# A change to a kernel

A Trainium2 kernel in raw Bass. Each change is traced through the code before it is run; then its result is given, and at the end why.

## The inputs

From the reference program:

~~~python
D_MODEL = 1024
BATCH = 1
SEQ = 256
DEPTH = 2
N_EVEN = (DEPTH + 1) // 2
N_ODD = DEPTH // 2
N_Q_HEADS = 8
N_KV_HEADS = 2
HEAD_DIM = 64
Q_GROUP = N_Q_HEADS // N_KV_HEADS
WINDOW = 128
ATTN_BLOCK = 128
ALIBI_MAX = 8.0
CONV_WIDTH_B = D_MODEL // 2
CONV_GROUPS_B = 8
CONV_K_B = 3
Q_DIM = N_Q_HEADS * HEAD_DIM
KV_DIM = N_KV_HEADS * HEAD_DIM
EVEN_IN = Q_DIM + 2 * KV_DIM + 3 * CONV_WIDTH_B
EVEN_MIX = Q_DIM + CONV_WIDTH_B
EVEN_SPLITS = (Q_DIM, Q_DIM + KV_DIM, Q_DIM + 2 * KV_DIM, Q_DIM + 2 * KV_DIM + CONV_WIDTH_B, Q_DIM + 2 * KV_DIM + 2 * CONV_WIDTH_B)
LRU_WIDTH = D_MODEL
LRU_HEADS = 8
LRU_HEAD_DIM = LRU_WIDTH // LRU_HEADS
CONV_K_C = 4
LRU_C = 8.0
D_FF = (D_MODEL * 7) // 2
N_EXPERTS = 8
TOP_K = 2
MOE_BLOCK = 128
NORM_EPS = 1e-6
NEG_INF = -1e30
ROPE_THETA = 10000.0
Q_BLOCK = 128
BIG = 1e9
NSA_HEADS = 8
NSA_KV_GROUPS = 2
NSA_HEADS_PER_GROUP = NSA_HEADS // NSA_KV_GROUPS
CMP_BLOCK = 32
CMP_STRIDE = 16
CMP_HIDDEN = 256
SLC_BLOCK = 64
SLC_TOPK = 16
def setup_inputs(seed=0):
    out = dict(first_inputs(seed))
    for name, value in second_inputs(seed + 1).items():
        if name != "x":
            out[name + "_2"] = value
    return out
def setup_inputs(seed=0):
    import zlib
    import numpy as np
    out = dict(_drawn_inputs(seed))
    spreads = {}
    factors = {'hy_q_gain': 6.118,
     'hy_k_gain': 2.854,
     'rg_gate_a_b': 50.456,
     'rg_gate_x_b': 28.748,
     'cmp_pos_k_2': 32.298,
     'cmp_pos_v_2': 3.238,
     'diff_lk1_2': 5.555,
     'diff_lk2_2': 8.0,
     'sgu_norm_2': 7.964,
     'b_merge_2': 8.0,
     'hy_sinks': 8.0,
     'diff_subln_2': 2.954}
    for name, (base, spread) in spreads.items():
        noise = np.random.default_rng([zlib.crc32(name.encode()), seed]).standard_normal(out[name].shape)
        drawn = base * np.exp(spread * noise) if base else spread * noise
        out[name] = __import__('jax').numpy.asarray(drawn.astype(out[name].dtype))
    for name, factor in factors.items():
        out[name] = (out[name] * factor).astype(out[name].dtype)
    return out
~~~

## The kernel

This version passes the check below. Parts that the changes do not touch are left out, as marked.

~~~python
import math
from contextlib import ExitStack
import numpy as np
import concourse.bass as bass
from concourse import mybir
F32 = mybir.dt.float32
I32 = mybir.dt.int32
U32 = mybir.dt.uint32
ACT = mybir.ActivationFunctionType
ALU = mybir.AluOpType
AX = mybir.AxisListType
P = 128
D = 1024
KT = D // P
T = 256
TT_ = T // P
HD = 64
EPS = 1e-6
# ... lines 19 to 21 left out
COLS = 256
NEXP = 8
NCMP = 15
CAP = 96
STEPS_1 = 3584 // COLS
STEPS_2 = 2816 // COLS
# ... lines 28 to 37 stand in the diff
RG_ORDER = ["x0", "x1", "x2", "g0", "g1", "x3", "g2", "g3", "y0", "g4", "g5", "y1", "g6", "g7", "y2", "y3"]
def job_starts(layers):
    act = [("params_a", 1), ("hy_in", 7), ("params_b", 1), ("hy_heads", 3), ("hy_probs", 6 + 2), ("hy_attn", 2),
           ("rg_mix", 4 + 4 + 8), ("moe_scatter", NEXP)]
    dve = [("norm0", 4), ("hy_pv", 4), ("hy_out", 4), ("norm1", 4), ("norm2", 4), ("rg_out", 4),
# ... lines 43 to 52 stand in the diff
    for jobs in (act, dve):
# ... lines 54 to 72 left out
def fused_two_blocks(nc, ins, out):
    L2 = ins["w_in_2"].shape[0]
    JOB = job_starts(L2)
    SLOT = slot_starts(L2)
    with ExitStack() as ctx:
# ... lines 78 to 80 left out
        def sem(name):
            if name not in sems:
                sems[name] = ctx.enter_context(nc.semaphore(name))
            return sems[name]
        X = sb("x_res", [P, TT_, D])
        hT = sb("h_feat", [P, KT, T])
        ring = sb("weight_ring", [P, SLOTS, SLOTW])
        PJ = sb("proj", [P, 7680])
        ST = sb("stage", [P, 5120])
        TT = sb("heads_feat", [P, 6144])
        SG = sb("merge_gates", [P, 6144])
        GT = sb("gelu_tmp", [P, 2048])
        SC = sb("scores", [P, 2, 4, T])
        PT = sb("probs_feat", [P, 2, 1024])
        ident = sb("ident", [P, P])
        causal = sb("causal", [P, T])
# ... lines 97 to 130 left out
        tri = PJ[:, 3328:3328 + P]
# ... lines 132 to 142 left out
        THS = GT[:, 0:8 * CAP].rearrange("p (a n) -> p a n", a=2)
        AAS = GT[:, 1024:1024 + 8 * CAP].rearrange("p (a n) -> p a n", a=2)
        AA = GT[:, 1024:2048].rearrange("p (a n) -> p a n", a=2)
# ... lines 146 to 154 stand in the diff
        BM = SG[:, 0:2048].rearrange("p (h s) -> p h s", h=8)
        RY = PJ[:, 0:2048].rearrange("p (n t) -> p n t", t=T)
# ... lines 157 to 192 left out
        vms = small[:, 292:300].rearrange("p (t h) -> p t h", t=2)
        vrs = small[:, 300:308].rearrange("p (t h) -> p t h", t=2)
# ... lines 195 to 209 left out
        def col(name, i):
            return COL[:, at[name] + i:at[name] + i + 1]
        def half(name, i):
            return HCOL[:, at[name] + i:at[name] + i + 1]
# ... lines 214 to 217 left out
        sgn_row = BR[:, 904:1416]
# ... lines 219 to 224 stand in the diff
            pv_full += [n + 4 + 6 + u + 1 for u in range(12)]
# ... lines 226 to 228 left out
        def fill_slot(l, c):
            first = FILL["blocks"]
            return SLOT[f"fill_a{l}"] + c if c < first else SLOT[f"fill_b{l}"] + c - first
        def w_slot(q):
            return ring[:, q % SLOTS, :]
        def chunk(w, c0, n=COLS):
            return w.rearrange("(k p) n -> p k n", p=P)[:, :, bass.ds(c0, n)]
# ... lines 236 to 243 left out
        def _(sp):
            def load(q, src, shape=None, ecount=None):
                if ecount is not None or q >= SLOTS:
                    sp.wait_ge(sem("slots_used"), q - SLOTS + 1 + (0 if ecount is None else ecount))
                dst = w_slot(q)
                if shape is not None:
                    dst = dst.rearrange("p (k n) -> p k n", k=shape)
                sp.dma_start(dst, src).then_inc(sem(f"slot_in{q % SLOTS}"), 16)
# ... lines 252 to 306 left out
                sp.wait_ge(sem("slots_used"), SLOT["in0"])
# ... lines 308 to 331 left out
            sp.wait_ge(sem("slots_used"), SLOT["ffn0"] + 1)
            for a, n in enumerate(("rg_gate_a_w", "rg_gate_x_w")):
                sp.dma_start(RGW[:, a, :, :], ins[n][0].rearrange("h i j -> i h j")).then_inc(sem("rg_gates_in"), 16)
# ... lines 335 to 344 left out
            for l in range(L2):
                columns(f"in{l}", ins["w_in_2"][l], [COLS * c for c in range(5)] + [1304 + COLS * c for c in range(6)])
                def fills(cs):
                    for c in cs:
                        load(fill_slot(l, c), chunk(ins["w_in_2"][l], 1304 + COLS * (6 + c)) if c < N_Z else
                             chunk(ins["w_merge_2"][l], COLS * (c - N_Z)), KT)
                fills(range(FILL["blocks"]))
                for i, w in enumerate((ins["cmp_k_w1_2"][l], ins["cmp_v_w1_2"][l])):
# ... lines 353 to 362 stand in the diff
                sp.wait_ge(sem("y_ready"), t + 1)
# ... lines 364 to 366 left out
        def _(pool):
# ... lines 368 to 400 left out
            def power(out_, in_, name):
                pool.wait_ge(sem("ms_ready"), powers[0] + 1)
                powers[0] += 1
                shape = list(in_.shape)
                pool.tensor_tensor(out_, in_, mhalf[:, 0:in_.free_size()] if len(shape) == 2 else
                                   mhalf[:, 0:in_.free_size()].rearrange("p (a b) -> p a b", a=shape[1]),
                                   ALU.pow).then_inc(sem("rstd_ready"), 1)
# ... lines 408 to 452 left out
        def _(pe):
            n_act, n_dve, n_slot = [0], [0], [0]
            def act_job(emit, slot_job=False):
                n = n_act[0]
                if n >= 2:
                    pe.wait_ge(sem("act_drained"), n - 1)
                emit(ps[:, n % 2, :]).then_inc(sem("slots_used" if slot_job else "act_full"), 1)
                n_act[0] += 1
            def dve_job(emit, slot_job=False):
                n = n_dve[0]
                if n >= 2:
                    pe.wait_ge(sem("dve_drained"), n - 1)
                emit(ps[:, 2 + n % 2, :]).then_inc(sem("slots_used" if slot_job else "dve_full"), 1)
                n_dve[0] += 1
# ... lines 467 to 471 left out
            def transposed(src, kin=P, width=P):
                def emit(bank):
                    for m in range(2):
                        for t in range(TT_):
                            mm = pe.transpose(bank[0:width, m * T + t * P:m * T + t * P + kin], src(m, t),
                                              ident[0:kin, 0:kin])
                    return mm
                return emit
# ... lines 480 to 483 left out
            def token_major(lhs, w, n=COLS, kt=KT):
                def emit(bank):
                    for t in range(TT_):
                        for k in range(kt):
                            mm = (paired if n < P else pe.matmul)(bank[:, t * n:(t + 1) * n], lhs(k, t), w[:, k, :],
                                                                  start=(k == 0), stop=(k == kt - 1))
                    return mm
                return emit
            def feature_major(w, rhs, kt=KT, m0=0):
                def emit(bank):
                    for m in range(2):
                        for k in range(kt):
                            mm = pe.matmul(bank[:, m * T:(m + 1) * T], w[:, k, m0 + m * P:m0 + (m + 1) * P], rhs(k),
                                           start=(k == 0), stop=(k == kt - 1))
                    return mm
                return emit
# ... lines 500 to 509 left out
                pe.wait_ge(sem("dve_drained"), JOB[f"norm{i}_end"])
            def h_part(i, k):
                if k % 2 == 0:
                    pe.wait_ge(sem("dve_drained"), JOB[f"norm{i}"] + k // 2 + 1)
# ... lines 514 to 541 left out
                    mm.then_inc(sem("slots_used" + over), 1)
# ... lines 543 to 551 left out
                mm.then_inc(sem("slots_used" + over), 1)
# ... lines 553 to 556 left out
                pe.wait_ge(sem("act_drained"), n_act[0])
# ... lines 558 to 578 left out
                pe.wait_ge(sem("act_drained"), n_act[0])
                pe.wait_ge(sem("dve_drained"), n_dve[0])
# ... lines 581 to 594 left out
                            mm.then_inc(sem("slots_used"), 1)
# ... lines 596 to 607 left out
                        mm.then_inc(sem("slots_used"), 1)
# ... lines 609 to 667 left out
            units = [0]
            def attention(q_of, k_of, v_of, dv, kinds, between=None):
                u0 = units[0]
                todo = [(kd, t, g) for kd in range(kinds) for t in range(TT_) for g in range(2)]
                def scores(i):
                    kd, t, g = todo[i]
# ... lines 674 to 677 left out
                    for i_ in range(4):
                        h = HEAD_AT[4 * g + i_]
                        mm = pe.matmul(ps[:, 4 + 2 * (u % 2) + i_ // 2, (i_ % 2) * T:(i_ % 2) * T + nk],
# ... lines 681 to 692 stand in the diff
                            for m in range(4):
                                h, s = (m, 0) if t == 0 else (2 * j + m // 2, m % 2)
                                mm = pe.transpose(bank[:, m * P:(m + 1) * P], SC[:, u % 2, h, s * P:(s + 1) * P],
                                                  ident[:, :])
# ... lines 697 to 702 stand in the diff
                    def emit(bank, kd=kd, t=t, g=g, u=u):
# ... lines 704 to 727 left out
            pe.wait_ge(sem("act_drained"), JOB["hy_heads_end"])
# ... lines 729 to 734 left out
            pe.wait_ge(sem("dve_drained"), JOB["hy_pv_end"])
            for j in range(2):
                act_job(transposed(lambda m, t: OS[:, t, (2 * j + m) * P:(2 * j + m + 1) * P]))
            pe.wait_ge(sem("act_drained"), JOB["hy_attn_end"])
# ... lines 739 to 755 left out
                def emit(bank, h=h):
                    pe.matmul(bank[:, 0:T], RGW[:, 0, h, :], RC[:, h, :], start=True, stop=True)
                    return pe.matmul(bank[:, T:2 * T], RGW[:, 1, h, :], RC[:, h, :], start=True, stop=True)
                act_job(emit)
            def z_part(c):
                def part(k, t):
                    if c == 0 and t == 0:
                        pe.wait_ge(sem("rg_z_ready"), k + 1)
                    return TTv[:, k, t * P:(t + 1) * P]
                return part
# ... lines 766 to 793 left out
                def turned(bank):
                    for t in range(TT_):
                        mm = pe.transpose(bank[0:CAP, t * P:(t + 1) * P], SELG[:, t, e, :], ident[:, :])
                    return mm
# ... lines 798 to 803 left out
            for l in range(L2):
# ... lines 805 to 810 left out
                filled = [0]
                def fill(count):
                    for _ in range(count):
                        assert n_slot[0] == fill_slot(l, filled[0])
                        w = slot().rearrange("p (k n) -> p k n", k=KT)
                        act_job(token_major(h_tok, w) if filled[0] < N_Z else feature_major(w, h_all), True)
                        filled[0] += 1
# ... lines 818 to 831 left out
                def emit(bank):
                    for k in range(8):
                        for j in range(4):
                            mm = pe.matmul(bank[32 * j:32 * j + 32, 0:COLS],
                                           BT[:, j // 2, 8 * (j % 2) + k, :, :].rearrange("p g n -> p (g n)"),
                                           ws[j][:, k, :], start=(k == 0), stop=(k == 7))
                            if k == 7 and j < 3:
                                mm.then_inc(sem("slots_used"), 1)
                    return mm
                act_job(emit, True)
                pe.wait_ge(sem("act_drained"), JOB[f"cmp_raw{l}_end"])
                pe.wait_ge(sem("cmp_sum_ready"), 1)
                def emit(bank):
                    for m in range(2):
                        mm = pe.matmul(bank[:, m * 64:(m + 1) * 64], CR[:, m * P:(m + 1) * P], cmp_sum[:, :],
                                       start=True, stop=True)
# ... lines 848 to 853 stand in the diff
                        mm = pe.matmul(bank[:, 0:30], w2k[:, m, :, :].rearrange("p a d -> p (a d)"), hid[:, 0, m, :],
                                       start=(m == 0), stop=(m == 1))
                    return mm
                act_job(emit)
                def emit(bank):
                    for g in range(2):
                        for m in range(2):
                            mm = pe.matmul(bank[:, g * HD:(g + 1) * HD], hidv[:, m, g, :, :].rearrange("p a b -> p (a b)"),
# ... lines 862 to 868 stand in the diff
                            for i in range(4):
# ... lines 870 to 882 left out
                pe.wait_ge(sem("act_drained"), JOB[f"cmp_probs{l}_end"])
                for t in range(TT_):
                    def emit(bank):
                        for g in range(2):
                            mm = pe.matmul(bank[:, g * T:(g + 1) * T], PT[:, 0, (t * 2 + g) * P:(t * 2 + g + 1) * P],
                                           VB[:, g, :, :].rearrange("p a d -> p (a d)"), start=True, stop=True)
# ... lines 889 to 909 stand in the diff
                def kf(kd, h):
                    i = 12 + h // 2 if kd == 2 else (16, 18)[kd] + h // 4
                    return TTv[half_of(h), i, :]
                def vf(kd, h, s):
                    if kd == 2:
# ... lines 915 to 935 stand in the diff
        @block.scalar
        def _(act):
            n_job = [0]
            n_full = [0]
            def drain(move, q=None):
                n = n_job[0]
                if q is None:
                    n_full[0] += 1
                    act.wait_ge(sem("act_full"), n_full[0])
                else:
                    act.wait_ge(sem("slots_used"), q + 1)
                move(ps[:, n % 2, :]).then_inc(sem("act_drained"), 1)
                n_job[0] += 1
            def copy(out_, in_):
                return act.activation(out_, in_, ACT.Copy)
# ... lines 951 to 966 left out
                act.wait_ge(sem("slots_used" + over), q + 1)
# ... lines 968 to 1001 left out
                    act.wait_ge(sem("slots_used"), q0 + MOE_SLOTS + es)
# ... lines 1003 to 1017 left out
            units = [0]
            def attention(kinds, sinks=False, between=None):
                u0 = units[0]
                todo = [(kd, t, g) for kd in range(kinds) for t in range(TT_) for g in range(2)]
                def exps(i):
                    kd, t, g = todo[i]
# ... lines 1024 to 1032 left out
                exps(0)
# ... lines 1034 to 1046 stand in the diff
            norm("x_in", 32)
            load_rows(act, col_b, P, rows_b, "params_b_in")
            drain(lambda bank: copy(COL[:, 0:na], bank[:, 0:na]))
            def hy_in(i):
                c = HY_ORDER[i]
                if i < 3:
                    drain(lambda bank: copy(QKV[:, :, c * COLS:(c + 1) * COLS],
                                            bank.rearrange("p (t n) -> p t n", t=2)), SLOT["hy_in"] + i)
                else:
                    drain(lambda bank: copy(HYC[:, 2 * (c - 3):2 * (c - 3) + 2, :],
# ... lines 1057 to 1059 left out
            drain(lambda bank: copy(COL[:, P:P + nb], bank[:, 0:nb]))
            act.wait_ge(sem("act_drained"), JOB["params_b_end"])
            act.activation(HCOL[:, 0:na], COL[:, 0:na], ACT.Copy, scale=0.5).then_inc(sem("half_cols"), 1)
            act.activation(HCOL[:, P:P + nb], COL[:, P:P + nb], ACT.Copy, scale=0.5).then_inc(sem("half_cols"), 1)
            act.wait_ge(sem("half_cols"), 2)
            for j in range(3):
                drain(lambda bank: copy(TTv[:, 2 * j:2 * j + 2, :], bank.rearrange("p (m n) -> p m n", m=2)))
# ... lines 1067 to 1096 left out
                act.wait_ge(sem("act_drained"), n_job[0])
# ... lines 1098 to 1123 left out
            for l in range(L2):
# ... lines 1125 to 1133 left out
                act.dma_start(sgn_row, ins["sgu_norm_2"][l].partition_broadcast(P)).then_inc(sem("small_w_in"), 16)
# ... lines 1135 to 1137 left out
                act.dma_start(w2v[:, :, :], ins["cmp_v_w2_2"][l].rearrange("(m p) d -> p m d", p=P)).then_inc(
                    sem("small_w_in"), 16)
                def inputs(c, q):
                    drain(lambda bank: copy(PJ2[:, :, c * COLS:(c + 1) * COLS],
                                            bank.rearrange("p (t n) -> p t n", t=2)), q)
                for c in range(11):
                    inputs(c, SLOT[f"in{l}"] + c)
                drain(lambda bank: act.activation(GA[:, :, :], bank[:, 0:48].rearrange("p (t n) -> p t n", t=2),
                                                  ACT.Tanh, scale=0.5))
                filled = [0]
                def fill(count):
                    for _ in range(count):
                        c = filled[0] - N_Z
                        def move(bank):
                            for m in range(2):
                                x = act.activation(SGv[:, 2 * c + m, :], bank[:, m * T:(m + 1) * T], ACT.Tanh,
# ... lines 1154 to 1166 stand in the diff
                    v = bank[:, 0:2 * 64].rearrange("p (m i g n) -> p m i g n", m=2, i=2, g=2)
                    for i in range(2):
                        x = copy(hid[:, i, :, :].rearrange("p m (g n) -> p m g n", g=2), v[:, :, i, :, 0:NCMP])
                    return x
                drain(hidden)
# ... lines 1172 to 1177 stand in the diff
                        for h in range(4):
                            x = copy(VB[32 * h:32 * h + 32, g, h, :], bank[32 * h:32 * h + 32, g * HD:(g + 1) * HD])
                    return x
# ... lines 1181 to 1200 stand in the diff
            act.activation(GT[:, 0:D], X[:, 0, :], ACT.Square, accum_out=ssq[:, 0:1]).then_inc(sem("sum_squares"), 1)
            act.wait_ge(sem("ffn_out"), 2 + L2)
            act.dma_start(SG[:, 0:D], ins["final_norm_2"].partition_broadcast(P)).then_inc(sem("final_gain_in"), 16)
            act.wait_ge(sem("sum_squares"), 2 * norms[0] + 1)
            act.activation(GT[:, 0:D], X[:, 1, :], ACT.Square, accum_out=ssq[:, 1:2]).then_inc(sem("sum_squares"), 1)
        @block.vector
        def _(dve):
            n_job = [0]
            links = [0]
            def link(ins_):
                links[0] += 1
                ins_.then_inc(sem("dve_linked"), 1)
                dve.wait_ge(sem("dve_linked"), links[0])
            n_full = [0]
            def drain(move, q=None, extra=None):
                n = n_job[0]
                if q is None:
                    n_full[0] += 1
                    dve.wait_ge(sem("dve_full"), n_full[0])
                else:
                    dve.wait_ge(sem("slots_used"), q + 1)
                if extra is not None:
                    extra(ps[:, 2 + n % 2, :])
                move(ps[:, 2 + n % 2, :]).then_inc(sem("dve_drained"), 1)
                n_job[0] += 1
            norms, powers = [0], [0]
            def tt(o, a, b, op):
# ... lines 1228 to 1235 stand in the diff
                i = norms[0]
                dve.wait_ge(sem("sum_squares"), 2 * i + 2)
                dve.tensor_scalar(ms, ssq, 1.0 / D, EPS, ALU.mult, ALU.add).then_inc(sem("ms_ready"), 1)
                powers[0] += 1
                dve.wait_ge(sem("rstd_ready"), powers[0])
                dve.tensor_scalar(XN[:, 1, :], X[:, 1, :], rstd[:, 1:2], None, ALU.mult).then_inc(sem("xn_ready"), 1)
                if i == 0:
                    dve.wait_ge(sem("act_drained"), JOB["params_a_end"])
                for j in range(4):
                    g = COL[:, gain + 2 * j:gain + 2 * j + 2].unsqueeze(2).to_broadcast([P, 2, T])
                    drain(lambda bank: tt(hT[:, 2 * j:2 * j + 2, :], bank.rearrange("p (m n) -> p m n", m=2), g, ALU.mult))
                norms[0] += 1
            def residual(scale, c, name):
                drain(lambda bank: stt(X[:, :, c * COLS:(c + 1) * COLS], bank.rearrange("p (t n) -> p t n", t=2), scale,
# ... lines 1250 to 1257 left out
                dve.wait_ge(sem("slots_used" + over), q + 1 + up)
# ... lines 1259 to 1278 left out
                dve.wait_ge(sem("slots_used"), q0 + 3 * steps)
# ... lines 1280 to 1328 left out
            units = [0]
            def attention(kinds, mask_of, finish, sinks=False):
                u0 = units[0]
                todo = [(kd, t, g) for kd in range(kinds) for t in range(TT_) for g in range(2)]
                def masked(i):
                    kd, t, g = todo[i]
                    u = u0 + i
                    nk = P * (t + 1)
# ... lines 1337 to 1343 stand in the diff
                    dve.wait_ge(sem("scores_read"), u + 1)
                    link(dve.tensor_reduce(mx[:, b, :], s, AX.X, ALU.max))
                    if sinks:
                        sk = sink_row[:, 4 * g:4 * g + 4].rearrange("p (c r) -> p r c", r=2)
                        mv = mx[:, b, :].rearrange("p (r c) -> p r c", r=2)
                        link(tt(mv, mv, sk, ALU.max))
# ... lines 1350 to 1358 stand in the diff
                    if sinks:
                        dve.wait_ge(sem("sinks_ready"), u + 1)
# ... lines 1361 to 1366 stand in the diff
                link(tt(o, x, x, ALU.mult))
                link(dve.tensor_scalar(o, o, 0.044715, 1.0, ALU.mult, ALU.add))
                return tt(o, o, x, ALU.mult)
            norm(at["norm_mix"])
            dve.wait_ge(sem("act_drained"), JOB["hy_in"] + 3)
# ... lines 1372 to 1391 left out
            dve.wait_ge(sem("act_drained"), JOB["hy_in_end"])
# ... lines 1393 to 1405 left out
            dve.wait_ge(sem("act_drained"), JOB["hy_probs_end"])
# ... lines 1407 to 1458 left out
                dve.wait_ge(sem("act_drained"), JOB["rg_mix"] + RG_ORDER.index(f"x{n // 2}") + 1)
# ... lines 1460 to 1469 left out
                dve.wait_ge(sem("act_drained"), JOB["rg_mix"] + RG_ORDER.index(f"y{i}") + 1)
# ... lines 1471 to 1508 left out
            dve.wait_ge(sem("dve_drained"), n_job[0])
# ... lines 1510 to 1529 left out
            dve.wait_ge(sem("dve_drained"), n_job[0])
# ... lines 1531 to 1548 left out
            dve.wait_ge(sem("dve_drained"), n_job[0])
# ... lines 1550 to 1560 left out
            for l in range(L2):
# ... lines 1562 to 1576 left out
                    dve.wait_ge(sem("act_drained"), JOB[f"in{l}"] + (c0 + HD * nh - 1) // COLS + 1)
# ... lines 1578 to 1598 left out
                dve.wait_ge(sem("act_drained"), JOB[f"in{l}_end"])
                link(dve.tensor_scalar(GA[:, :, :], GA[:, :, :], 1.0, 0.5, ALU.add, ALU.mult))
                dve.wait_ge(sem("act_drained"), JOB[f"heads{l}_end"])
                dve.memset(BT_PAD, 0.0).then_inc(sem("cmp_blocks_ready"), 1)
                for i in range(2):
                    for g in range(2):
                        src = TTv[:, 20 + 2 * i + g, :].rearrange("p (n j a) -> p n j a", j=8, a=2)
                        for a in range(2):
                            for w in range(2):
                                s_in = src[64 * a:64 * a + 64, w:w + NCMP, :, a].rearrange("p n j -> p j n")
                                pcol = posT[64 * a:64 * a + 64, i, :].rearrange("p (j a) -> p j a", a=2)[
# ... lines 1610 to 1615 stand in the diff
                gelu_in(hf, gi).then_inc(sem("cmp_gelu_in"), 1)
                dve.wait_ge(sem("cmp_gelu_tanh"), l + 1)
                link(stt(hf, gi, 1.0, hf, ALU.add, ALU.mult))
# ... lines 1619 to 1626 left out
                for par in range(2):
# ... lines 1628 to 1633 left out
                    drain(logits)
# ... lines 1635 to 1640 stand in the diff
                link(tt(pc, pc, cmask1[:, :, 0:NCMP].unsqueeze(2).to_broadcast([P, 2, 8, NCMP]), ALU.mult))
                dve.memset(GT[:, 0:512].rearrange("p (h n) -> p h n", n=32)[:, :, NCMP:32], 0.0).then_inc(
# ... lines 1643 to 1671 stand in the diff
                for t in range(TT_):
# ... lines 1673 to 1679 stand in the diff
                    if kd < 2:
                        link(tt(rin[:, b, :], rin[:, b, :], gav[:, t, 4 * g:4 * g + 4, kd + 1], ALU.mult))
                        tmp = GT[:, 0:256]
                        drain(lambda bank: tt(tmp.rearrange("p (h d) -> p h d", d=HD),
                                              bank[:, 0:256].rearrange("p (h d) -> p h d", d=HD),
# ... lines 1685 to 1691 stand in the diff
                    drain(lambda bank: tt(tmp, bank.rearrange("p (h d) -> p h d", d=P),
                                          rin[:, b, :].unsqueeze(2).to_broadcast([P, 4, P]), ALU.mult))
                    dve.wait_ge(sem("dve_drained"), n_job[0])
# ... lines 1695 to 1702 left out
                for t in range(TT_):
                    oo = o[:, t, :].rearrange("p (h d) -> p h d", d=P)
# ... lines 1705 to 1721 stand in the diff
                ffn(f"ffn{1 + l}", STEPS_2)
            i = norms[0]
            dve.wait_ge(sem("sum_squares"), 2 * i + 2)
            dve.tensor_scalar(ms, ssq, 1.0 / D, EPS, ALU.mult, ALU.add).then_inc(sem("ms_ready"), 1)
# ... lines 1726 to 1728 left out
            for t in range(TT_):
                stt(XN[:, t, :], X[:, t, :], rstd[:, t:t + 1], SG[:, 0:D], ALU.mult, ALU.mult).then_inc(sem("y_ready"), 1)
# ... lines 1731 to 1755 left out
~~~

## The check

Each version is built for the chip and then run in the instruction-level simulator with its race detector on. The run must end, and the outputs must be finite and agree with the reference within bounds. A version can fail by a data race, a semaphore race, a deadlock, NaN or inf, wrong values, a read of memory that it has not written, or a refusal by the build. The simulator fills memory that was never written with NaN and refuses most reads of bytes that still belong to an earlier tile.

## Change 1, to the kernel above

~~~diff
--- before.py
+++ after.py
@@ -28,10 +28,12 @@
 MCOLS = 512
 STEPS_M = 3584 // MCOLS
 MOE_SLOTS = 6 * STEPS_M
-FILL = {"blocks": 1, "gelu": 1, "softmax": 2, "sgu": 2, "end": 1, "units": (0, 1, 1, 1, 1, 0, 1, 1, 1, 0, 1, 1, 0)}
+FILL = {"blocks": 2, "gelu": 2, "softmax": 2, "sgu": 1, "end": 1, "units": (1, 0, 0, 1, 1, 1, 0, 1, 1, 0, 0, 1, 1)}
+TURN_AT = 9
+BRANCH_ORDER = (0, 2, 1)
 N_Z = 4
 assert sum(FILL["units"]) + sum(n for k, n in FILL.items() if k != "units") == N_Z + 12
-assert FILL["blocks"] + FILL["gelu"] + FILL["softmax"] >= N_Z
+assert FILL["blocks"] + FILL["gelu"] >= N_Z
 ROWS_IN = 2 * 5 + 2
 GELU_C = math.sqrt(2.0 / math.pi)
 TWO_PI = 2.0 * math.pi
@@ -43,10 +45,10 @@
            ("norm3", 4), ("router", 1), ("ranks", 1), ("moe_gather", 2 * NEXP)]
     for l in range(layers):
         act += [(f"in{l}", 12), (f"pos{l}", 1), (f"heads{l}", 12), (f"fill_blocks{l}", FILL["blocks"]),
-                (f"cmp_raw{l}", 1), (f"hidden{l}", 1), (f"fill_gelu{l}", FILL["gelu"]), (f"cmp_kv{l}", 2),
-                (f"fill_softmax{l}", FILL["softmax"]), (f"cmp_probs{l}", 4), (f"fill_sgu{l}", FILL["sgu"]),
-                (f"sgu_w{l}", 1), (f"probs{l}", 18 + sum(FILL["units"])), (f"fill_end{l}", FILL["end"]),
-                (f"mixers{l}", 6)]
+                (f"cmp_raw{l}", 1), (f"hidden{l}", 1), (f"fill_gelu{l}", FILL["gelu"]), (f"sgu_w{l}", 1),
+                (f"cmp_kv{l}", 2), (f"fill_softmax{l}", FILL["softmax"]), (f"cmp_probs{l}", 4),
+                (f"fill_sgu{l}", FILL["sgu"]), (f"probs{l}", 18 + sum(FILL["units"]) + 4),
+                (f"fill_end{l}", FILL["end"]), (f"mixers{l}", 2)]
         dve += [(f"norm{4 + 2 * l}", 4), (f"cmp_logits{l}", 2), (f"cmp_pv{l}", 2), (f"sgu{l}", 2),
                 (f"pv{l}", 12), (f"branch{l}", 12), (f"out{l}", 4), (f"norm{5 + 2 * l}", 4)]
     starts = {}
@@ -146,9 +148,13 @@
         XN = ST[:, 0:2048].rearrange("p (t d) -> p t d", t=TT_)
         STv = ST[:, :].rearrange("p (t c) -> p t c", t=TT_)
         OS = ST[:, 0:3072].rearrange("p (t c) -> p t c", t=TT_)
+        MX = ST[:, 3072:5120].rearrange("p (n t) -> p n t", t=T)
         TTv = TT[:, :].rearrange("p (n t) -> p n t", t=T)
         SGv = SG[:, :].rearrange("p (n t) -> p n t", t=T)
         PJ2 = PJ[:, :].rearrange("p (t c) -> p t c", t=TT_)
+        SW = PJ2[:, 0, 0:512].rearrange("p (g s) -> p g s", g=4)
+        SWT = PJ2[:, 1, 0:512].rearrange("p (g s) -> p g s", g=4)
+        GZ = PJ2[:, :, 1280:2304]
         QKV = PJ[:, 0:1536].rearrange("p (t c) -> p t c", t=TT_)
         HYC = PJ[:, 1536:1536 + 3072].rearrange("p (n t) -> p n t", t=T)
         HYX = PJ[:, 4608:4608 + 4 * 258].rearrange("p (n t) -> p n t", t=258)
@@ -219,6 +225,18 @@
         HEAD_AT = [4 * g + 2 * (i % 2) + i // 2 for g in range(2) for i in range(4)]
         POWER_ORDER = ["norm", "hy_heads", "norm", "norm", "norm"] + L2 * ["norm", "sgu", "diff", "norm"] + ["norm"]
         norm_powers = [i for i, n in enumerate(POWER_ORDER) if n == "norm"]
+        probs_full, n = [], 5
+        for t in (0, 0, 1, 1):
+            n += t + 1
+            probs_full.append(n)
+        n += 2 + 8 + NEXP
+        for l in range(L2):
+            n += 1 + 1 + 12 + 1 + 1 + 2 + 4
+            for u in range(12):
+                n += (0, 0, 1, 1)[u % 4] + 1
+                probs_full.append(n)
+                n += 4 if u == TURN_AT else 0
+            n += 2
         pv_full = [4 + u + 1 for u in range(4)]
         n = 4 + 4 + 4 + 4 + 4 + 1 + 1 + 2 * NEXP
         for l in range(L2):
@@ -353,10 +371,10 @@
                     for h in range(2):
                         load(SLOT[f"cmp{l}"] + 2 * i + h, chunk(w[h * D:(h + 1) * D, :], 0), KT)
                 fills(range(FILL["blocks"], N_Z + 12))
-                for i in range(3):
+                for n, i in enumerate(BRANCH_ORDER):
                     w = ins[("w_branch_a_2", "w_branch_b_2", "w_branch_c_2")[i]][l]
                     for h in range(2):
-                        load(SLOT[f"branch{l}"] + 2 * i + h, chunk(w, 512 * h, 512), 4)
+                        load(SLOT[f"branch{l}"] + 2 * n + h, chunk(w, 512 * h, 512), 4)
                 columns(f"out{l}", ins["w_out_2"][l], [COLS * c for c in range(4)])
                 ffn(f"ffn{1 + l}", ins["w_ffn1_2"][l], ins["w_ffn3_2"][l], ins["w_ffn2_2"][l], STEPS_2)
             for t in range(TT_):
@@ -681,12 +699,11 @@
                                        q_of(kd, h, t), k_of(kd, h)[:, 0:nk], start=True, stop=True)
                     mm.then_inc(sem("scores_full"), 1)
                 scores(0)
+                scores(1)
                 if between is not None:
                     between(-1)
                 for i, (kd, t, g) in enumerate(todo):
                     u = u0 + i
-                    if i + 1 < len(todo):
-                        scores(i + 1)
                     pe.wait_ge(sem("probs_ready"), u + 1)
                     for j in range(t + 1):
                         def emit(bank, t=t, j=j, u=u):
@@ -697,6 +714,8 @@
                             return mm
                         act_job(emit)
                     copied = n_act[0]
+                    if i + 2 < len(todo):
+                        scores(i + 2)
                     if between is not None:
                         between(i)
                     pe.wait_ge(sem("act_drained"), copied)
@@ -848,6 +867,12 @@
                     return mm
                 act_job(emit)
                 fill(FILL["gelu"])
+                pe.wait_ge(sem("sgu_w_masked"), l + 1)
+                def emit(bank):
+                    for g in range(4):
+                        mm = pe.transpose(bank[:, g * P:(g + 1) * P], SW[:, g, :], ident[:, :])
+                    return mm
+                act_job(emit)
                 pe.wait_ge(sem("cmp_hidden_ready"), 3 * (l + 1))
                 def emit(bank):
                     for m in range(2):
@@ -862,7 +887,7 @@
                                            w2v[:, m, :], start=(m == 0), stop=(m == 1))
                     return mm
                 act_job(emit)
-                pe.wait_ge(sem("act_drained"), JOB[f"cmp_kv{l}_end"])
+                pe.wait_ge(sem("act_drained"), JOB[f"cmp_kv{l}"] + 1)
                 for par in range(2):
                     def emit(bank):
                         for t in range(TT_):
@@ -889,21 +914,15 @@
                         return mm
                     dve_job(emit)
                 fill(FILL["sgu"])
-                pe.wait_ge(sem("sgu_w_masked"), l + 1)
-                def emit(bank):
-                    for g in range(4):
-                        mm = pe.transpose(bank[:, g * P:(g + 1) * P], SC[:, 0, g, 0:P], ident[:, :])
-                    return mm
-                act_job(emit)
-                pe.wait_ge(sem("act_drained"), JOB[f"sgu_w{l}_end"])
                 pe.wait_ge(sem("sgu_v_ready"), 2 * (l + 1))
                 for t in range(TT_):
                     def emit(bank):
                         for g in range(4):
-                            mm = pe.matmul(bank[:, g * P:(g + 1) * P], SC[:, 1, g, 0:P],
+                            mm = pe.matmul(bank[:, g * P:(g + 1) * P], SWT[:, g, :],
                                            PJ2[:, t, 3328 + g * P:3328 + (g + 1) * P], start=True, stop=True)
                         return mm
                     dve_job(emit)
+                sgu_done = n_dve[0]
                 def qf(kd, h, t):
                     base = (4, 4, 8)[kd]
                     return TTv[half_of(h), base + h // 2, t * P:(t + 1) * P]
@@ -915,21 +934,34 @@
                         return PJ2[:, s, 2304 + (h // 2) * P:2304 + (h // 2 + 1) * P]
                     b = (896, 1152)[kd] + HD * (h // 4)
                     return PJ2[:, s, b:b + HD]
-                attention(qf, kf, vf, lambda kd: (HD, HD, P)[kd], 3, lambda i: fill(FILL["units"][i + 1]))
+                def turned(j):
+                    act_job(transposed(lambda m, t: OS[:, t, (2 * j + m) * P:(2 * j + m + 1) * P]))
+                def meanwhile(i):
+                    fill(FILL["units"][i + 1])
+                    if i == TURN_AT:
+                        pe.wait_ge(sem("nsa_ready"), 4 * (l + 1))
+                        pe.wait_ge(sem("dve_drained"), sgu_done)
+                        for j in (0, 1, 4, 5):
+                            turned(j)
+                attention(qf, kf, vf, lambda kd: (HD, HD, P)[kd], 3, meanwhile)
                 fill(FILL["end"])
-                pe.wait_ge(sem("mixers_ready"), 2 * (l + 1))
-                for j in range(6):
-                    act_job(transposed(lambda m, t: OS[:, t, (2 * j + m) * P:(2 * j + m + 1) * P]))
-                pe.wait_ge(sem("act_drained"), JOB[f"mixers{l}_end"])
-                for i in range(3):
+                for n, i in enumerate(BRANCH_ORDER):
+                    if i == 1:
+                        pe.wait_ge(sem("mixers_ready"), 2 * (l + 1))
+                        turned(2)
+                        turned(3)
+                        pe.wait_ge(sem("act_drained"), JOB[f"mixers{l}_end"])
                     for h in range(2):
                         w = slot().rearrange("p (k n) -> p k n", k=4)
                         for c in range(2):
-                            dve_job(feature_major(w, lambda k: TTv[:, 4 * i + k, :], 4, c * COLS), c == 1)
-                pe.wait_ge(sem("mixed_ready"), 8 * (l + 1))
+                            dve_job(feature_major(w, lambda k: TTv[:, 4 * n + k, :], 4, c * COLS), c == 1)
+                def mixed(k, t):
+                    if k % 2 == 0 and t == 0:
+                        pe.wait_ge(sem("mixed_ready"), 8 * l + 4 + k // 2 + 1)
+                    return MX[:, k, t * P:(t + 1) * P]
                 for c in range(4):
                     w = slot().rearrange("p (k n) -> p k n", k=KT)
-                    dve_job(token_major(h_tok, w), True)
+                    dve_job(token_major(mixed, w), True)
                 norm(5 + 2 * l)
                 ffn(f"ffn{1 + l}", STEPS_2, 5 + 2 * l)
                 ffn_drained()
@@ -1034,13 +1066,13 @@
                 if between is not None:
                     between(-1)
                 for i, (kd, t, g) in enumerate(todo):
-                    if i + 1 < len(todo):
-                        exps(i + 1)
                     u = u0 + i
                     for j in range(t + 1):
                         if u >= 2 and j == 0:
                             act.wait_ge(sem("dve_full"), pv_full[u - 2])
                         drain(lambda bank: copy(PT[:, u % 2, j * 512:(j + 1) * 512], bank))
+                    if i + 1 < len(todo):
+                        exps(i + 1)
                     if between is not None:
                         between(i)
                 units[0] += len(todo)
@@ -1154,13 +1186,21 @@
                                                    scale=0.5, bias=half("b_merge_2", 24 * l + 2 * c + m))
                             return x
                         if c < 0:
-                            inputs(11 + filled[0], fill_slot(l, filled[0]))
+                            def z_part(bank, i=filled[0]):
+                                z = bank.rearrange("p (t n) -> p t n", t=2)
+                                copy(PJ2[:, :, 2816 + COLS * i:2816 + COLS * (i + 1)], z)
+                                return act.activation(GZ[:, :, COLS * i:COLS * (i + 1)], z, ACT.Square,
+                                                      scale=math.sqrt(0.044715))
+                            drain(z_part, fill_slot(l, filled[0]))
                         else:
                             drain(move, fill_slot(l, filled[0]))
                         filled[0] += 1
                 drain(lambda bank: copy(posT[:, :, :], bank[:, 0:64].rearrange("p (i j) -> p i j", i=2)))
                 for j in range(12):
                     drain(lambda bank: copy(TTv[:, 2 * j:2 * j + 2, :], bank.rearrange("p (m n) -> p m n", m=2)))
+                    if j == 1:
+                        act.dma_start(SW[:, :, :], ins["sgu_w_2"][l].rearrange("g t s -> t g s")).then_inc(
+                            sem("sgu_w_in"), 16)
                 fill(FILL["blocks"])
                 drain(lambda bank: copy(CR, bank[:, 0:COLS]), SLOT[f"cmp{l}"] + 3)
                 def hidden(bank):
@@ -1172,6 +1212,7 @@
                 act.wait_ge(sem("cmp_gelu_in"), l + 1)
                 act.activation(GT[:, 256:376], GT[:, 256:376], ACT.Tanh, scale=GELU_C).then_inc(sem("cmp_gelu_tanh"), 1)
                 fill(FILL["gelu"])
+                drain(lambda bank: copy(SWT[:, :, :], bank.rearrange("p (g s) -> p g s", g=4)))
                 drain(lambda bank: copy(kcT[:, :], bank[:, 0:30]))
                 def diag(bank):
                     for g in range(2):
@@ -1181,20 +1222,27 @@
                 drain(diag)
                 act.wait_ge(sem("cmp_shifted"), l + 1)
                 act.activation(GT[:, 0:512], GT[:, 0:512], ACT.Exp).then_inc(sem("cmp_exp"), 1)
+                act.wait_ge(sem("sgu_gelu_in"), l + 1)
+                act.activation(GZ, GZ, ACT.Tanh, scale=GELU_C).then_inc(sem("sgu_gelu_tanh"), 1)
                 fill(FILL["softmax"])
                 for i in range(4):
                     drain(lambda bank: copy(PT[:, 0, i * P:(i + 1) * P], bank[:, 0:P]))
-                act.wait_ge(sem("dve_drained"), JOB[f"cmp_pv{l}_end"])
-                act.dma_start(SC[:, 0, :, 0:P], ins["sgu_w_2"][l].rearrange("g t s -> t g s")).then_inc(
-                    sem("sgu_w_in"), 16)
+                act.wait_ge(sem("sgu_z_ready"), l + 1)
+                for t in range(TT_):
+                    act.activation(GZ[:, t, 512:1024], PJ2[:, t, 3328:3840], ACT.Square,
+                                   accum_out=vrs[:, t, 0:1]).then_inc(sem("sgu_squares"), 1)
                 fill(FILL["sgu"])
-                drain(lambda bank: copy(SC[:, 1, :, 0:P], bank.rearrange("p (g s) -> p g s", g=4)))
-                act.wait_ge(sem("sgu_gelu_in"), l + 1)
-                act.activation(GT[:, :], GT[:, :], ACT.Tanh, scale=GELU_C).then_inc(sem("sgu_gelu_tanh"), 1)
-                attention(3, between=lambda i: fill(FILL["units"][i + 1]))
+                def turned(j):
+                    drain(lambda bank: copy(TTv[:, 2 * j:2 * j + 2, :], bank.rearrange("p (m n) -> p m n", m=2)))
+                def meanwhile(i):
+                    fill(FILL["units"][i + 1])
+                    if i == TURN_AT:
+                        for j in range(4):
+                            turned(j)
+                attention(3, between=meanwhile)
                 fill(FILL["end"])
-                for j in range(6):
-                    drain(lambda bank: copy(TTv[:, 2 * j:2 * j + 2, :], bank.rearrange("p (m n) -> p m n", m=2)))
+                turned(4)
+                turned(5)
                 norm("dve_drained", JOB[f"out{l}_end"])
                 ffn(f"ffn{1 + l}", STEPS_2)
             act.wait_ge(sem("x_first_ready"), 1 + L2)
@@ -1228,8 +1276,8 @@
                 return dve.tensor_tensor(o, a, b, op)
             def stt(o, a, s, b, op0, op1):
                 return dve.scalar_tensor_tensor(out=o, in0=a, scalar=s, in1=b, op0=op0, op1=op1)
-            def power(out_, sums, n, name):
-                dve.tensor_scalar(out_, sums, 1.0 / n, EPS, ALU.mult, ALU.add).then_inc(sem("ms_ready"), 1)
+            def power(out_, sums, n, name, eps=EPS):
+                dve.tensor_scalar(out_, sums, 1.0 / n, eps, ALU.mult, ALU.add).then_inc(sem("ms_ready"), 1)
                 powers[0] += 1
                 dve.wait_ge(sem("rstd_ready"), powers[0])
             def norm(gain):
@@ -1337,7 +1385,7 @@
                     b = u % 2
                     dve.wait_ge(sem("scores_full"), u + 1)
                     if u >= 2:
-                        dve.wait_ge(sem("dve_full"), pv_full[u - 2])
+                        dve.wait_ge(sem("act_full"), probs_full[u - 2])
                     s = SC[:, b, :, 0:nk]
                     stt(s, ps[:, 4 + 2 * b:6 + 2 * b, :].rearrange("p a (c n) -> p (a c) n", c=2)[:, :, 0:nk],
                         HD ** -0.5, mask_of(g, nk), ALU.mult, ALU.add).then_inc(sem("scores_read"), 1)
@@ -1350,9 +1398,8 @@
                         link(tt(sks[:, b, :].rearrange("p (r c) -> p r c", r=2), sk, mv, ALU.subtract))
                     dve.tensor_scalar(nmx[:, b, :], mx[:, b, :], -1.0, None, ALU.mult).then_inc(sem("maxima_ready"), 1)
                 masked(0)
+                masked(1)
                 for i, (kd, t, g) in enumerate(todo):
-                    if i + 1 < len(todo):
-                        masked(i + 1)
                     u = u0 + i
                     b = u % 2
                     dve.wait_ge(sem("probs_ready"), u + 1)
@@ -1361,6 +1408,8 @@
                         link(tt(sm[:, b, :], sm[:, b, :], ske[:, b, :], ALU.add))
                     link(dve.reciprocal(rin[:, b, :].rearrange("p (c r) -> p r c", r=2),
                                         sm[:, b, :].rearrange("p (r c) -> p r c", r=2)))
+                    if i + 2 < len(todo):
+                        masked(i + 2)
                     finish(kd, t, g, b)
                 units[0] += len(todo)
             def gelu_in(x, o):
@@ -1610,6 +1659,12 @@
                                     :, 8 * w:8 * w + 8, a].unsqueeze(2).to_broadcast([64, 8, NCMP])
                                 tt(BT[64 * a:64 * a + 64, i, 8 * w:8 * w + 8, g, 0:NCMP], s_in, pcol, ALU.add).then_inc(
                                     sem("cmp_blocks_ready"), 1)
+                dve.wait_ge(sem("sgu_w_in"), 16 * (l + 1))
+                tri = GT[:, 0:512].rearrange("p (g s) -> p g s", g=4)
+                link(dve.tensor_scalar(tri, causal[:, P:T].unsqueeze(1).to_broadcast([P, 4, P]), 0.0, 0.5, ALU.is_equal,
+                                       ALU.mult))
+                tt(SW, SW, tri, ALU.mult).then_inc(sem("sgu_w_masked"), 1)
+                dve.wait_ge(sem("sgu_w_masked"), l + 1)
                 dve.wait_ge(sem("act_drained"), JOB[f"hidden{l}_end"])
                 hf = hid[:, :, :, :].rearrange("p i m n -> p (i m n)")
                 gi = GT[:, 256:376]
@@ -1635,6 +1690,9 @@
                 dve.wait_ge(sem("dve_drained"), n_job[0])
                 link(dve.tensor_reduce(cmx, pc, AX.X, ALU.max))
                 tt(pc, pc, cmx.unsqueeze(3).to_broadcast([P, 2, 8, NCMP]), ALU.subtract).then_inc(sem("cmp_shifted"), 1)
+                z = PJ2[:, :, 2816:3840]
+                dve.wait_ge(sem("act_drained"), JOB[f"fill_gelu{l}_end"])
+                stt(GZ, GZ, 1.0, z, ALU.add, ALU.mult).then_inc(sem("sgu_gelu_in"), 1)
                 dve.wait_ge(sem("cmp_exp"), l + 1)
                 link(dve.tensor_reduce(csm, pc, AX.X, ALU.add))
                 link(dve.reciprocal(csm, csm))
@@ -1643,29 +1701,17 @@
                     sem("cmp_probs_ready"), 1)
                 gav = GA[:, :, :].rearrange("p t (h j) -> p t h j", j=3)
                 link(tt(csm, csm, gav[:, :, :, 0], ALU.mult))
+                dve.wait_ge(sem("sgu_gelu_tanh"), l + 1)
+                stt(z, GZ, 1.0, z, ALU.add, ALU.mult).then_inc(sem("sgu_z_ready"), 1)
                 for t in range(TT_):
                     drain(lambda bank: tt(OS[:, t, 0:512].rearrange("p (h d) -> p h d", d=HD),
                                           bank.rearrange("p (h d) -> p h d", d=HD),
                                           csm[:, t, :].unsqueeze(2).to_broadcast([P, 8, HD]), ALU.mult))
                 dve.wait_ge(sem("dve_drained"), n_job[0])
                 dve.wait_ge(sem("small_w_in"), 16 * 9 * (l + 1))
-                dve.wait_ge(sem("sgu_w_in"), 16 * (l + 1))
-                lower = causal[:, P:T].unsqueeze(1).to_broadcast([P, 4, P])
-                tri = GT[:, 0:512].rearrange("p (g s) -> p g s", g=4)
-                link(dve.tensor_scalar(tri, lower, 0.0, None, ALU.is_equal))
-                tt(SC[:, 0, :, 0:P], SC[:, 0, :, 0:P], tri, ALU.mult).then_inc(sem("sgu_w_masked"), 1)
-                dve.wait_ge(sem("sgu_w_masked"), l + 1)
-                z = PJ2[:, :, 2816:3840]
-                dve.wait_ge(sem("act_drained"), JOB[f"fill_softmax{l}_end"])
-                gz = GT[:, :].rearrange("p (t c) -> p t c", t=2)
-                gelu_in(z, gz).then_inc(sem("sgu_gelu_in"), 1)
-                dve.wait_ge(sem("sgu_gelu_tanh"), l + 1)
-                link(stt(z, gz, 1.0, z, ALU.add, ALU.mult))
-                link(dve.tensor_scalar(z, z, 0.5, None, ALU.mult))
                 v = z[:, :, 512:1024]
-                link(tt(gz[:, :, 0:512], v, v, ALU.mult))
-                link(dve.tensor_reduce(vrs[:, :, 0], gz[:, :, 0:512], AX.X, ALU.add))
-                power(vms[:, :, 0:4], vrs[:, :, 0:1].to_broadcast([P, 2, 4]), 512, "sgu")
+                dve.wait_ge(sem("sgu_squares"), 2 * (l + 1))
+                power(vms[:, :, 0:4], vrs[:, :, 0:1].to_broadcast([P, 2, 4]), 512, "sgu", 4 * EPS)
                 for t in range(TT_):
                     stt(v[:, t, :], v[:, t, :], vrs[:, t, 0:1], sgn_row, ALU.mult, ALU.mult).then_inc(
                         sem("sgu_v_ready"), 1)
@@ -1673,7 +1719,7 @@
                     def move(bank):
                         for g in range(4):
                             r = stt(OS[:, t, 1024 + g * P:1024 + (g + 1) * P], bank[:, g * P:(g + 1) * P],
-                                    col("sgu_b_2", 4 * l + g), z[:, t, g * P:(g + 1) * P], ALU.add, ALU.mult)
+                                    half("sgu_b_2", 4 * l + g), z[:, t, g * P:(g + 1) * P], ALU.add, ALU.mult)
                         return r
                     drain(move)
                 def finish(kd, t, g, b):
@@ -1685,7 +1731,11 @@
                                               rin[:, b, :].unsqueeze(2).to_broadcast([P, 4, HD]), ALU.mult))
                         dve.wait_ge(sem("dve_drained"), n_job[0])
                         o = OS[:, t, g * 256:(g + 1) * 256]
-                        link(tt(o, o, tmp, ALU.add))
+                        if kd == 0:
+                            link(tt(o, o, tmp, ALU.add))
+                        else:
+                            tt(o, o, tmp, ALU.add).then_inc(sem("nsa_ready"), 1)
+                            dve.wait_ge(sem("nsa_ready"), 4 * l + 2 * t + g + 1)
                         return
                     link(tt(rin[:, b, :], rin[:, b, :], nlam, ALU.mult))
                     tmp = GT[:, 0:512].rearrange("p (h d) -> p h d", d=P)
@@ -1705,17 +1755,21 @@
                     link(tt(oo, oo, vrs[:, t, :].unsqueeze(2).to_broadcast([P, 4, P]), ALU.mult))
                     stt(oo, oo, 1.0 - lam_init, subln.unsqueeze(1).to_broadcast([P, 4, P]), ALU.mult,
                         ALU.mult).then_inc(sem("mixers_ready"), 1)
-                for i in range(3):
+                for n, i in enumerate(BRANCH_ORDER):
+                    if n == 0:
+                        dve.wait_ge(sem("act_drained"), JOB[f"probs{l}_end"])
+                    elif n == 1:
+                        dve.wait_ge(sem("act_drained"), JOB[f"fill_end{l}_end"])
                     for c in range(4):
-                        o = hT[:, 2 * c:2 * c + 2, :]
+                        o = MX[:, 2 * c:2 * c + 2, :]
                         g = SGv[:, 8 * i + 2 * c:8 * i + 2 * c + 2, :]
-                        tmp = o if i == 0 else GT[:, 0:512].rearrange("p (m t) -> p m t", m=2)
+                        tmp = o if n == 0 else GT[:, 0:512].rearrange("p (m t) -> p m t", m=2)
                         drain(lambda bank: stt(tmp, g, 1.0, bank.rearrange("p (m t) -> p m t", m=2), ALU.add, ALU.mult),
-                              SLOT[f"branch{l}"] + 2 * i + c // 2 if c % 2 else None)
+                              SLOT[f"branch{l}"] + 2 * n + c // 2 if c % 2 else None)
                         dve.wait_ge(sem("dve_drained"), n_job[0])
-                        if i:
+                        if n:
                             tt(o, o, tmp, ALU.add).then_inc(sem("mixed_ready"), 1)
-                            dve.wait_ge(sem("mixed_ready"), 8 * l + 4 * (i - 1) + c + 1)
+                            dve.wait_ge(sem("mixed_ready"), 8 * l + 4 * (n - 1) + c + 1)
                 for c in range(4):
                     residual(0.5, c, f"out{l}")
                 norm(at["ffn_norm_2"] + 8 * l)
~~~

### Trace

1. Hunks, in order.
 - `FILL`, `TURN_AT`, `BRANCH_ORDER`: fill counts. `job_starts`: `sgu_w` earlier, `probs` +4, `mixers` 2.
 - Views: `MX` in ST; `SW`, `SWT`, `GZ` in PJ. New table `probs_full`.
 - SP: branch weights load in order 0, 2, 1.
 - PE: scores two units ahead; `sgu_w` transpose moved; `cmp_kv` wait shortened; four turns at unit 9; branches by `n`; out projection reads `MX`.
 - ACT: exps after the drains; `z_part`; SW DMA after head job 1; tanh on `GZ`; Square with `accum_out`.
 - DVE: `masked` two ahead on `act_full`; gelu split; `nsa_ready`; branch loop by `n`.

2. Counts. Units sum to 1+0+0+1+1+1+0+1+1+0+0+1+1 = 8, the others to 2+2+2+1+1 = 8, total 16 = N_Z+12. Blocks+gelu = 4 = N_Z, so all z chunks land before `fill_gelu{l}_end`. The ACT list in_, pos, heads, blocks, raw, hidden, gelu, sgu_w, kv, softmax, probs4, sgu, probs matches the PE and ACT program order.

3. `probs_full`. Non-slot ACT jobs before attention: params_a 1, params_b 1, hy_heads 3 = 5. Units then give 6, 7, 9, 11. Then hy_attn 2, gates 8, scatter 8 = 29. Layer 0 adds gates 1, pos 1, heads 12, hidden 1, sgu_w 1, kv 2, cmp_probs 4 = 22, so 51; its first unit is 52. Fills and cmp_raw count on `slots_used`. Four turns are added after unit 9 and two after the layer. The table agrees with the issue.

4. Does `masked(i+2)` overwrite SC too early? It waits `act_full >= probs_full[u-2]`, the last transpose of the same SC half. TensorE matmuls start and complete in program order, so earlier transposes are done too. ACT's exp of that unit is finished, because `probs_ready` u+1 was awaited. `sm` is read by the linked reciprocal before `masked(i+2)` raises `maxima_ready`, which the next exps on that half need. `rin` is written only after the preceding finish. The dropped `pv_full` wait protected PT, and ACT still has it.

5. Deadlock in the new pipeline? First trip: PE scores 0 and 1, DVE masks both, ACT exps(0); PE transposes 0, ACT drains and runs exps(1); PE scores(2) needs unit 0 read; DVE masks 2 and then finishes 0. Middle, i=5: masked(7) needs scores(7), issued before the wait on `copied`; finish(5) then needs pv(5), which needs dve job 3 drained, and finish(3) preceded masked(6). Last: no scores beyond 11. The guard inside `scores` is left out; its condition at two ahead is already met by unit i's `probs_ready`. No cycle appears.

6. Turn at 9. PE waits `nsa_ready` 4(l+1), raised by finish(4..7). DVE reaches finish(7) after masked(9), and pv(7) was issued two trips before. `sgu_done` covers the sgu drains. Turns 0, 1, 4, 5 read OS 0:512 and 1024:1536. ACT puts them in TTv 0..7, last used by kd 0/1 queries; kd 2 uses 8..11 and 12..15. ACT waits for later PE jobs, so those queries are read. DVE is then writing other OS columns or none of these.

7. Branch inputs. n=0 reads TTv 0..3 (nsa, weight a), n=1 TTv 4..7 (sgu, weight c), n=2 TTv 8..11 (diff, weight b). Is the first read ordered after ACT? Unit 10's `copied` exceeds the four turn jobs, which closes it. n=2 waits `mixers{l}_end`. Gates use `8 * i`: i=0 chunks 0..3, i=2 chunks 8..11. Only chunk 11 is in `fill_end`, and n=1 waits for it. SP's `2 * n + h` agrees with PE slots and DVE's `q`.

8. `MX`: ST 3072:5120, disjoint from OS 0:3072. STv's head reads ended before `heads{l}_end`. In n=2, `mixed_ready` reaches 8l+4+c+1 for chunk c, which is `k // 2`; the PE wait is identical. Out matmuls finish before residual and the next norm. hT now stays untouched.

9. Gelu arithmetic. Square with scale sqrt(0.044715) gives 0.044715z²; `(GZ+1)*z`; tanh; `(GZ+1)*z` is twice gelu. For v, the squares quadruple and eps is `4 * EPS`, so the normalised value is unchanged. u is doubled; SW is masked by 0.5 and the bias is `half(...)`: 0.5·2 = 1. HCOL was written by ACT long before later `act_drained` values that DVE awaited.

10. Gelu order. DVE waits `fill_gelu{l}_end`, then raises `sgu_gelu_in`; ACT has raised `cmp_exp` already on `cmp_shifted`, so neither waits on the other. `sgu_gelu_tanh` precedes DVE's z write, `sgu_z_ready` precedes Square, and `sgu_squares` 2(l+1) precedes `power`, so the accumulator value is not read stale by DVE. ScalarE supports an accumulator output, and all these operands are SBUF.

11. `z_part` uses two ScalarE instructions on one bank, with the increment on the second. The engine is a FIFO and the copy is before it. GZ (PJ2 1280:2304) holds raw diff q/k, consumed before the heads were transposed. Aliases in lines 157 to 192 are left out.

12. sgu weights. SW is PJ2[:,0,0:512], raw q. The ACT DMA follows drain j=1, so PE's transposes for jobs 0 and 1 are complete. Does another reader remain? The rotated-query preparation on DVE or POOL may read these columns; whether PE awaits it before job 0 or 1 is in left-out lines. The printed lines do not show this race. DVE waits `sgu_w_in` 16(l+1), masks, and PE waits `sgu_w_masked`.

13. `tri` in GT 0:512: DVE has awaited `heads{l}_end`, and the following wait on `sgu_w_masked` orders its reading before `gi` in GT 256:376. Where BT lies is not printed; PE may still read BT then. SWT's copy is before `cmp_kv`+1, which PE awaits, so the deleted `sgu_w` wait is covered. VB's diag copy is covered by `cmp_probs{l}_end` before its matmul.

14. Removed ACT wait on `cmp_pv` end: it stood before the DMA into SC, which now goes elsewhere. `masked(0)` and `masked(1)` write SC after `scores_full`, following PE's cmp_pv matmuls. PSUM scores banks 4..7 are separate from banks 0..3.

15. Weighing. Every printed count, wait and scaling agrees, and no fault is found. The riskiest new access is the SW DMA over raw queries at j==1; the drain of job 1 closes it for the PE reads, and only a hidden reader could break it. The forecast is a pass, with a data race as the main alternative.

Verdict before the run: it passes the check (chance of passing: 70 in 100).

### Result

The version passed the check. It also gave the right result on a Trainium2 chip.

## Why change 1 passed

A near version failed with a data race:

~~~text
RaceCondition: Single-core race (core 0)
READ(merge_gates) without proper synchronization with prior op WRITE(merge_gates) which is Activation instruction #369, but this READ is only synchronized with Activation instructions through #368.
Prior Instruction I-7231 : ACT Activation wait:S[slots_used]>=433 out=[dt.float32@merge_gates_set+5120:[[6144, 128], [1, 256]]] in=[dt.float32@ps_set:[[4096, 128], [1, 256]], dt.float32@half_cols_set+180:[[256, 128], [1, 1]], 0.5, 0] func=ActivationFunctionType.Tanh 
[cut]
~~~

From that version to this one:

~~~diff
--- before.py
+++ after.py
@@ -1757,4 +1757,8 @@
                         ALU.mult).then_inc(sem("mixers_ready"), 1)
                 for n, i in enumerate(BRANCH_ORDER):
+                    if n == 0:
+                        dve.wait_ge(sem("act_drained"), JOB[f"probs{l}_end"])
+                    elif n == 1:
+                        dve.wait_ge(sem("act_drained"), JOB[f"fill_end{l}_end"])
                     for c in range(4):
                         o = MX[:, 2 * c:2 * c + 2, :]
~~~

The fragile place is the merge gates. Before the change, ACT ran all fills before its six `mixers` jobs, and PE awaited `mixers{l}_end` before any branch matmul, so DVE's gate reads were ordered through `dve_full` or `slots_used`. Now two branches run before that wait.

The near version has no ACT wait in the branch loop. Its message names a Tanh write at SG+5120. Since 5120/256 = 20 = 2·10+0, this is gate pair 10, fill 14. Fills 0 to 6 precede the units, fills 7 to 14 are the eight unit fills, and fill 15 is `end`. So fill 14 belongs to `between(11)`, after PE's last awaited `copied`. Its likely reader is n=1, i=2, c=2, since `8 * i + 2 * c` = 20.

`JOB[f"probs{l}_end"]` at n=0 covers pair 10. `JOB[f"fill_end{l}_end"]` at n=1 covers pair 11 as well, before either is read. At n=2, i=1 reads pairs 4 to 7, which are older still. The rule comes from the message: a cross-engine read needs a wait that covers the write. The skill's overview likewise says engines run in parallel and synchronize only through semaphores.

The trace in hindsight. Step 7 decided it: it matched `8 * i` to the gates and cited the n=1 wait. It did not mention that pair 10 is the last unit fill, which is where the near version raced.
Step 6 is false in "TTv 0..7, last used by kd 0/1 queries": `base = (4, 4, 8)[kd]` gives TTv 4..7 only; the readers of 0..3 are not printed.
Step 4 is false in "The dropped `pv_full` wait protected PT": in `masked` that wait stood before DVE's write of `SC[:, b, :, 0:nk]`, so it protected SC from PE's transposes. The new wait on `probs_full[u - 2]` takes over that duty, and PT is guarded by ACT's own `pv_full[u - 2]` wait.
Step 15 ranked the SW DMA as riskiest, yet step 12 closed it only for PE. The passing check settles that no race with a left-out reader was reported; BT's place in step 13 likewise. Steps 5, 11, 12 and 13 rested partly on left-out lines.
The chip result was right too. The near version on a chip: not run.

To carry over. When consumers are moved ahead of a wait that also ordered another engine's side writes, map each buffer chunk to the job that writes it, and check that a wait covers the last such job before the chunk's first read.
